# Two-FFN transformer layer with stick-breaking and dilated attention on one core

A Trainium2 kernel in raw Bass, and a series of changes to it. Each change is traced through the code, then its result is given.

The kernel runs one transformer layer on 512 positions: a half-step FFN, a mixer with stick-breaking and dilated attention, a gated output projection and a second half-step FFN. Weights stream as units through a four-slot ring; the scalar and vector engines split each into `w_hi` and `w_lo`, and the tensor engine forms three products per unit into one of four `acc` banks. In the mixer the scalar, vector and tensor engines walk the same list `MIX_STEPS`, which interleaves unit halves (`Ua`, `Ub`) with attention steps; a `fin` step turns a finished unit into its high and low operand copies. Each `fin` ends with one vector increment of `op_lo_done`, so the attention steps wait for a position in the unit order. Operand buffers of the stick-breaking pairs have two slots, released through `z_done` and `pv_done`.

## The inputs

The reference program's inputs, by name, type and shape:

~~~text
x: float32 [1, 512, 1024]
g_ffn1: float32 [1, 1024]
w1_a: float32 [1, 1024, 2816]
w3_a: float32 [1, 1024, 2816]
w2_a: float32 [1, 2816, 1024]
g_mix: float32 [1, 1024]
w_in: float32 [1, 1024, 4864]
b_gate: float32 [1, 2048]
w_sb_out: float32 [1, 512, 1024]
w_dil_out: float32 [1, 256, 1024]
w_o: float32 [1, 1024, 1024]
g_ffn2: float32 [1, 1024]
w1_b: float32 [1, 1024, 2816]
w3_b: float32 [1, 1024, 2816]
w2_b: float32 [1, 2816, 1024]
g_final: float32 [1024]
~~~

## The kernel

This version passes the check below. Parts that the changes do not touch are left out, as marked.

~~~python
from contextlib import ExitStack
import numpy as np
import concourse.bass as bass
from concourse import mybir
P = 128
SEQ = 512
D = 1024
KD = D // P
FF = 2816
NF = FF // P
CHUNKS = ((0, 8), (8, 8), (16, 6))
HD = 64
SB_PAIRS = 4
DL_PAIRS = 2
NG = 3
DIL = 4
BLK = SEQ // P
EPS = 1e-6
NEG = -1e30
RING = 4
FFN_UNITS = 3 * NF + 2
FFN_A = 0
MIX = 2 * NF + len(CHUNKS) * KD
MIX_UNITS = 3 * SB_PAIRS + (NG + 2) * DL_PAIRS
GATE = MIX + MIX_UNITS
END = GATE + KD
WO = END + 3 * KD
FFN_B = WO + KD
UNITS = FFN_B + 2 * NF + len(CHUNKS) * KD
DL_FILL = (2, 1, 2, 1, 2, 1, 2, 2, 1, 2, 1, 2, 1, 2, 1, 2)
START_STEPS = ([("x", 0)] + [("w", (u, 0)) for u in range(RING)] + [("x", k) for k in range(1, KD // 2)]
               + [("w", (0, 1)), ("sq", 0), ("sq", 1)] + [("x", k) for k in range(KD // 2, KD)]
               + [("sq", 2), ("w", (1, 1)), ("sq", 3), ("sq", 4), ("w", (2, 1)), ("sq", 5), ("sq", 6),
                  ("w", (3, 1)), ("sq", 7)])
END_COLS = ((0, 1024), (1024, 512), (1536, 256))
SB_BANKS = (((1, 0), (3, 384)), ((2, 0),), ((0, 0),))
SB_WIDTH = (512, 256, 512)
SB_AT = (0, 512, 768)
def chunk_base(base, c):
    return base + sum(2 * n + KD for _, n in CHUNKS[:c])
def unit_width(u):
    for base in (FFN_A, FFN_B):
        for c, (_, n) in enumerate(CHUNKS):
            at = chunk_base(base, c) + 2 * n
            if at <= u < at + KD:
                return n * P
    if END <= u < WO:
        return END_COLS[(u - END) % 3][1]
    return KD * P
def sb_block(i):
    for b, parts in enumerate(SB_BANKS):
        for blk, col in parts:
            if blk == i:
                return b, col
def mix_schedule():
    s = []
    held = []
    halves = [(half, u) for u in range(MIX, END) for half in ("Ua", "Ub")]
    def fill(n):
        for _ in range(n):
            half, u = halves.pop(0)
            s.append((half, u))
            if half == "Ua" and MIX < u <= GATE:
                s.append(("fin", u - 1))
            if half == "Ub" and u >= GATE:
                held.append(u)
        if ("dpv", 1) in s:
            while held:
                s.append(("gate", held.pop(0)))
    fill(2)
    s.append(("norm", 1))
    fill(4)
    s.append(("scores", 0))
    for h in range(2 * SB_PAIRS):
        wide = h // 2 == SB_PAIRS - 1
        fill(3 if wide else 2)
        if h:
            s.append(("y", h - 1))
        s.append(("suffix", h))
        fill(2 if wide else 1)
        s.append(("scores", h + 1) if h + 1 < 2 * SB_PAIRS else ("dscores", (0, 0)))
        s.append(("pv", h))
    blocks = [(j, r) for j in range(2 * DL_PAIRS) for r in range(DIL)]
    for n, (j, r) in enumerate(blocks):
        fill(DL_FILL[n] - 1)
        if n == 0:
            s.append(("y", 2 * SB_PAIRS - 1))
        if n + 1 < len(blocks):
            s.append(("dscores", blocks[n + 1]))
        s.append(("dadd", (j, r)))
        fill(1)
        if r == 0 and j:
            s.append(("dpv", j - 1))
        s.append(("dturn", (j, r)))
        s.append(("dlo", (j, r)))
        if r == 0 and j:
            s.append(("dy", j - 1))
    s.append(("dpv", 2 * DL_PAIRS - 1))
    fill(len(halves))
    s.append(("dy", 2 * DL_PAIRS - 1))
    return s
MIX_STEPS = mix_schedule()
FINS = [w for kind, w in MIX_STEPS if kind == "fin"]
def mix_kind(u):
    n = u - MIX
    if n < 3 * SB_PAIRS:
        return ("q", "k", "v")[n % 3], n // 3, 0
    n -= 3 * SB_PAIRS
    g = n % (NG + 2)
    return ("rq" if g < NG else ("rk", "rv")[g - NG]), n // (NG + 2), min(g, NG - 1)
ROPES = [u for u in FINS if mix_kind(u)[0] in ("rq", "rk")]
TURNED = [u for u in FINS if mix_kind(u)[0] in ("v", "rv")]
def build(nc, A, out):
    F32, F32R, BF16 = mybir.dt.float32, mybir.dt.float32r, mybir.dt.bfloat16
    ALU, ACT, AX = mybir.AluOpType, mybir.ActivationFunctionType, mybir.AxisListType
    ctx = ExitStack()
    with ctx:
        def sb(name, shape, dt=F32, where=ctx):
            return where.enter_context(nc.sbuf_tensor(name, shape, dt))
        def sem(name):
            return ctx.enter_context(nc.semaphore(name))
        x = sb("x", [P, KD, SEQ])
        xg_hi = sb("xg_hi", [P, KD, SEQ], F32R)
        xg_lo = sb("xg_lo", [P, KD, SEQ], F32R)
        w_raw = sb("w_raw", [P, RING, KD * P])
        w_hi = sb("w_hi", [P, RING, KD * P], F32R)
        w_lo = sb("w_lo", [P, RING, KD * P], F32R)
        rstd = sb("rstd", [P, SEQ])
# ... lines 129 to 158 left out
        with ExitStack() as mix:
            ys_hi = sb("ys_hi", [P, SB_PAIRS, SEQ], F32R, mix)
            ys_lo = sb("ys_lo", [P, SB_PAIRS, SEQ], F32R, mix)
            yd_hi = sb("yd_hi", [P, DL_PAIRS, SEQ], F32R, mix)
            yd_lo = sb("yd_lo", [P, DL_PAIRS, SEQ], F32R, mix)
            with ExitStack() as att:
                raw = sb("raw", [P, 2, SEQ], F32, att)
# ... lines 166 to 174 left out
                dq_lo, dk_hi, dk_lo, dv_hi, dv_lo = ([None, None] for _ in range(5))
                def dl_buffers(jp, where):
                    dq_hi[jp] = sb(f"dq_hi{jp}", [P, NG, SEQ], F32R, where)
                    dq_lo[jp] = sb(f"dq_lo{jp}", [P, NG, SEQ], F32R, where)
                    dk_hi[jp] = sb(f"dk_hi{jp}", [P, SEQ], F32R, where)
                    dk_lo[jp] = sb(f"dk_lo{jp}", [P, SEQ], F32R, where)
                    dv_hi[jp] = sb(f"dv_hi{jp}", [P, DIL, P], F32R, where)
                    dv_lo[jp] = sb(f"dv_lo{jp}", [P, DIL, P], F32R, where)
                with ExitStack() as s:
                    sq_hi = sb("sq_hi", [P, 2, SEQ], F32R, s)
# ... lines 185 to 197 left out
        acc = [ctx.enter_context(nc.psum_tensor(f"acc{i}", [P, SEQ], F32)) for i in range(RING)]
        pair_bank = ctx.enter_context(nc.psum_tensor("pair_bank", [P, 2 * SEQ], F32))
        bank = [pair_bank[:, 0:SEQ], pair_bank[:, SEQ:2 * SEQ]]
        bank += [ctx.enter_context(nc.psum_tensor(f"bank{i}", [P, SEQ], F32))[:] for i in (2, 3)]
# ... lines 202 to 232 left out
        op_hi_done = sem("op_hi_done")
        op_lo_done = sem("op_lo_done")
        z_done = sem("z_done")
        soft_step = sem("soft_step")
# ... lines 237 to 261 left out
        N_CONST = 9
        def half_cols(half):
            return slice(half * KD * P // 2, (half + 1) * KD * P // 2)
        def reads(u0, i):
            n = len([u for u in range(u0 % RING, u0, RING) if not MIX <= u < GATE])
            return n + i
        block = ctx.enter_context(nc.Block())
        @block.sync
        def _(sp):
            def load(u0, i, src):
                s = u0 % RING
                if u0 >= RING:
                    sp.wait_ge(wlo_done, 4 * i + (u0 - RING + 1))
                sp.dma_start(w_raw[:, s, 0:src.shape[-1]], src).then_inc(w_loaded[s], 16)
            def ffn(base, w13, w2, first):
                for c, (f0, n) in enumerate(CHUNKS):
                    u = chunk_base(base, c)
                    i0 = 0
                    if first and c == 0:
                        i0 = 1
                    if i0 == 1:
# ... lines 283 to 303 left out
            ffn(FFN_A, A["w13a"], A["w2a"], True)
            with sp.Fori(0, (MIX_UNITS - 2) // 4) as i:
                for j in range(4):
                    load(MIX + j, i, A["wmix"][4 * i + j])
            for u in range(GATE - 2, GATE):
                load(u, 0, A["wmix"][u - MIX])
            with sp.Fori(0, KD // 4) as i:
                for j in range(4):
                    load(GATE + j, i, A["wgate"][4 * i + j])
            with sp.Fori(0, KD // 4) as i:
                for j in range(12):
# ... lines 315 to 325 left out
        def _(act):
            def split_hi(u0, i, width):
                s = u0 % RING
                act.wait_ge(w_loaded[s], 16 * i + 16 * (u0 // RING + 1))
                act.wait_ge(unit_done, 4 * i + (u0 - RING + 1))
                act.activation(w_hi[:, s, 0:width], w_raw[:, s, 0:width], ACT.Copy).then_inc(whi_done, 1)
            def square(m, n):
                if m >= 3:
                    act.wait_ge(sum_done, (KD - 1) * n + m - 2)
                dst = sq[:, m % 2, :] if m else ssum[:]
                act.activation(dst, x[:, m, :], ACT.Square).then_inc(sq_done, 1)
            def rms(n):
                act.wait_ge(mean_done, n + 1)
                act.activation(mean[:], mean[:], ACT.Sqrt).then_inc(rms_done, 1)
            def up_pair(base, fbase, c, i, tail, n_norm=None):
                for j in (0, 1):
# ... lines 342 to 345 left out
                    for v in ahead:
                        split_hi(v, i, unit_width(v) if tail else KD * P)
                    if n_norm is not None and j == 0:
                        rms(n_norm)
                        act.preload_act_table_set("silu_and_others")
# ... lines 351 to 354 left out
            def ffn(base, fb, n_norm, n_next):
                for c, (f0, n) in enumerate(CHUNKS):
                    u = chunk_base(base, c)
                    lastpair = 1 if c == len(CHUNKS) - 1 else 0
                    lo = 1 if c == 0 else 0
                    if lo:
# ... lines 361 to 367 left out
                    for m in range(KD):
                        if u + m + 2 < UNITS:
                            split_hi(u + m + 2, 0, unit_width(u + m + 2))
                        if c == len(CHUNKS) - 1:
                            if m == 0:
                                act.preload_act_table_set("sqrt_and_others")
# ... lines 374 to 390 left out
            for kind, w in MIX_STEPS:
                if kind == "Ua":
                    split_hi(w + 2, 0, unit_width(w + 2))
                elif kind == "norm":
                    rms(w)
                    act.preload_act_table_set("natural_log_exp_and_others")
                elif kind == "gate":
                    act.wait_ge(acc_read[w % RING], reads(w, 0) + 1)
                    act.wait_ge(hbias_made, 1)
                    act.activation(gsb[:, w - GATE, :], gsb[:, w - GATE, :], ACT.Tanh, scale=0.5,
                                   bias=hbias[:, 0, w - GATE:w - GATE + 1]).then_inc(gate_done, 1)
                elif kind == "fin":
                    what, pair, g = mix_kind(w)
                    n = w - MIX
                    if what in "qk":
                        act.wait_ge(raw_done, n + 1)
                        dst = (sq_hi if what == "q" else sk_hi)[:, pair % 2, :]
                        src = raw[:, w % 2, :]
                    elif what in ("rq", "rk"):
                        act.wait_ge(rope_step, 2 * (ROPES.index(w) + 1))
                        dst = dq_hi[pair][:, g, :] if what == "rq" else dk_hi[pair][:]
                        src = roped[:]
                    else:
                        act.wait_ge(turned, TURNED.index(w) + 1)
                        if what == "v":
                            dst = sv_hi[:, pair % 2, :, :]
                            src = acc[w % RING][:].rearrange("p (b c) -> p b c", b=BLK)
                        else:
                            dst = dv_hi[pair][:]
                            src = acc[w % RING][:].rearrange("p (b c) -> p b c", b=DIL)
                    if what == "q" or what == "k":
                        if pair >= 2 and what == "q":
                            act.wait_ge(z_done, 3 * (2 * pair - 2))
                    if what == "v" and pair >= 2:
                        act.wait_ge(pv_done, 2 * pair - 2)
                    if what == "rq" and g == 0 and pair == 1:
                        act.wait_ge(pv_done, 2 * SB_PAIRS)
                    act.activation(dst, src, ACT.Copy).then_inc(op_hi_done, 1)
                elif kind == "scores":
                    for b in range(3):
                        t = 3 * w + b
                        e = ebuf[:, SB_AT[b]:SB_AT[b] + SB_WIDTH[b]]
                        act.wait_ge(z_done, t + 1)
                        if w:
                            act.wait_ge(a_split, 3 * (w - 1) + b + 1)
                        act.activation(e, bank[b][:, 0:SB_WIDTH[b]], ACT.Abs).then_inc(soft_step, 1)
                        act.wait_ge(soft_step, 3 * t + 1)
                        act.activation(e, e, ACT.Exp, scale=-1.0).then_inc(soft_step, 1)
                        act.wait_ge(soft_step, 3 * t + 2)
                        act.activation(e, e, ACT.Ln, bias=1.0).then_inc(soft_step, 1)
                elif kind == "suffix":
                    if w == 2 * SB_PAIRS - 1:
                        act.preload_act_table_set("exp_and_others")
                    for b in range(3):
# ... lines 445 to 451 left out
                elif kind == "dscores":
# ... lines 453 to 456 left out
                    if n == 0:
                        act.wait_ge(pv_done, 2 * SB_PAIRS)
                    act.activation(prob[:, n % 2, :], pair_bank[:, 0:6 * P], ACT.Exp,
                                   bias=stats[:, n % 2, 1:2], scale=HD ** -0.5,
                                   accum_out=stats[:, n % 2, 2:3]).then_inc(p_done, 1)
                elif kind == "dturn":
                    j, r = w
                    n = DIL * j + r
                    act.wait_ge(pt_turned, n + 1)
                    if r == 0 and j:
                        act.wait_ge(dpv_done, j)
                    act.activation(pT_hi[:, :, r * P:(r + 1) * P], bank[2].rearrange("p (b c) -> p b c", b=DIL),
# ... lines 469 to 487 left out
            for m in range(KD):
# ... lines 489 to 492 left out
                square(m, 2)
            ffn(FFN_B, NF, 2, 3)
            act.wait_ge(mean_done, 4)
            act.activation(col[:], col[:], ACT.Sqrt).then_inc(rms_done, 1)
        @block.vector
        def _(dve):
            def split_lo(u0, i, width):
                s = u0 % RING
                dve.wait_ge(whi_done, 4 * i + (u0 + 1))
                dve.wait_ge(unit_done, 4 * i + (u0 - RING + 1))
                dve.tensor_tensor(w_lo[:, s, 0:width], w_raw[:, s, 0:width], w_hi[:, s, 0:width].bitcast(F32),
                                  ALU.subtract).then_inc(wlo_done, 1)
            def prep(m, n):
                g = gains[:, n, m:m + 1]
                if n:
                    dve.tensor_scalar(xg_hi[:, m, :], x[:, m, :], g, None, ALU.mult).then_inc(xg_hi_done, 1)
                dve.wait_ge(xg_hi_done, KD * n + m + 1)
                dve.scalar_tensor_tensor(xg_lo[:, m, :], x[:, m, :], g, xg_hi[:, m, :].bitcast(F32),
                                         ALU.mult, ALU.subtract).then_inc(xg_lo_done, 1)
            def add_square(m, n):
                if m:
                    dve.wait_ge(sq_done, KD * n + m + 1)
                    if m > 1:
                        dve.wait_ge(sum_done, (KD - 1) * n + m - 1)
                    dve.tensor_tensor(ssum[:], ssum[:], sq[:, m % 2, :], ALU.add).then_inc(sum_done, 1)
            def norm(n):
                dve.wait_ge(sumsq_done, n + 1)
                dve.tensor_scalar(mean[:], bank[0], 1.0 / D, EPS, ALU.mult, ALU.add).then_inc(mean_done, 1)
                dve.wait_ge(rms_done, n + 1)
                dve.reciprocal(rstd[:], mean[:]).then_inc(rstd_done, 1)
                dve.wait_ge(rstd_done, n + 1)
            def up_pair(base, fbase, c, i, tail, n_norm=None):
                for j in (0, 1):
# ... lines 526 to 529 left out
                    for v in ahead:
                        split_lo(v, i, unit_width(v) if tail else KD * P)
                    if n_norm is not None and j == 0:
                        norm(n_norm)
                    for t, dst in ((0, gate), (1, up)):
# ... lines 535 to 543 left out
            def update_x(u, m, scale):
                s = u % RING
                dve.wait_ge(unit_done, u + 1)
                dve.scalar_tensor_tensor(x[:, m, :], acc[s][:], scale, x[:, m, :], ALU.mult,
                                         ALU.add).then_inc(acc_read[s], 1)
                return s, reads(u, 0)
            def ffn(base, fb, n_norm, n_next):
                for c, (f0, n) in enumerate(CHUNKS):
                    u = chunk_base(base, c)
                    lastpair = 1 if c == len(CHUNKS) - 1 else 0
                    lo = 1 if c == 0 else 0
                    if lo:
# ... lines 556 to 562 left out
                    for m in range(KD):
                        if u + m + 2 < UNITS:
                            split_lo(u + m + 2, 0, unit_width(u + m + 2))
                        s, before = update_x(u + m, m, 0.5)
                        if c == len(CHUNKS) - 1:
                            if n_next < 3:
                                dve.wait_ge(acc_read[s], before + 1)
# ... lines 570 to 572 left out
            def take_out(w):
                what, pair, g = mix_kind(w)
                if w - 2 >= MIX:
                    dve.wait_ge(op_lo_done, w - 2 - MIX + 1)
                dve.wait_ge(unit_done, w + 1)
                if what == "q":
                    dve.scalar_tensor_tensor(raw[:, w % 2, :], acc[w % RING][:], HD ** -0.5, rstd[:], ALU.mult,
                                             ALU.mult).then_inc(raw_done, 1)
# ... lines 581 to 606 left out
            for kind, w in MIX_STEPS:
# ... lines 608 to 620 left out
                elif kind == "fin":
# ... lines 622 to 625 left out
                    if what in "qk":
                        hi, lo = (sq_hi, sq_lo) if what == "q" else (sk_hi, sk_lo)
                        dve.wait_ge(op_hi_done, fin)
                        dve.tensor_tensor(lo[:, pair % 2, :], src, hi[:, pair % 2, :].bitcast(F32),
                                          ALU.subtract).then_inc(op_lo_done, 1)
                    elif what in ("rq", "rk"):
                        t = ROPES.index(w)
                        if t:
                            dve.wait_ge(op_lo_done, n)
                        dve.wait_ge(raw_done, fin)
                        dve.tensor_tensor(rope1[:], src, cos[:], ALU.mult).then_inc(rope_step, 1)
# ... lines 637 to 645 left out
                        dve.wait_ge(op_hi_done, fin)
                        dve.tensor_tensor(lo, roped[:], hi.bitcast(F32), ALU.subtract).then_inc(op_lo_done, 1)
                    elif what == "v":
                        dve.wait_ge(op_hi_done, fin)
                        dve.tensor_tensor(sv_lo[:, pair % 2, :, :],
                                          acc[w % RING][:].rearrange("p (b c) -> p b c", b=BLK),
                                          sv_hi[:, pair % 2, :, :].bitcast(F32), ALU.subtract).then_inc(op_lo_done, 1)
                    else:
                        dve.wait_ge(op_hi_done, fin)
                        dve.tensor_tensor(dv_lo[pair][:], acc[w % RING][:].rearrange("p (b c) -> p b c", b=DIL),
                                          dv_hi[pair][:].bitcast(F32), ALU.subtract).then_inc(op_lo_done, 1)
                elif kind == "scores":
                    for b in range(3):
# ... lines 659 to 661 left out
                        dve.scalar_tensor_tensor(ebuf[:, cols], bank[b][:, 0:SB_WIDTH[b]], 0.0, ebuf[:, cols],
                                                 ALU.max, ALU.add).then_inc(sp_step, 1)
                        dve.wait_ge(sp_step, 2 * t + 1)
                        if w:
# ... lines 666 to 685 left out
                elif kind == "dscores":
# ... lines 687 to 689 left out
                    dve.wait_ge(ds_done, n + 1)
                    dve.tensor_reduce(t[:, 0:1], pair_bank[:, 0:6 * P], AX.X, ALU.max).then_inc(max_step, 1)
                    dve.wait_ge(max_step, 2 * n + 1)
                    dve.tensor_scalar(t[:, 1:2], t[:, 0:1], -HD ** -0.5, None, ALU.mult).then_inc(max_step, 1)
# ... lines 694 to 746 left out
            for m in range(KD):
# ... lines 748 to 751 left out
                add_square(m, 2)
            ffn(FFN_B, NF, 2, 3)
            dve.wait_ge(sumsq_done, 4)
            dve.tensor_scalar(col[:], bank[2][:, 0:BLK], 1.0 / D, EPS, ALU.mult, ALU.add).then_inc(mean_done, 1)
# ... lines 756 to 766 left out
        def _(pool):
            pool.wait_ge(const_loaded, 16 * N_CONST)
            half = HD // 2
            for t, w in enumerate(ROPES):
                pool.wait_ge(raw_done, w - MIX + 1)
                if t:
                    pool.wait_ge(rope_step, 2 * t)
                for c in range(0, P, half):
                    to = c + half if c % HD == 0 else c - half
                    pool.tensor_tensor(rope2[to:to + half, :], raw[c:c + half, w % 2, :], sin[c:c + half, :],
                                       ALU.mult).then_inc(rotated, 1)
        @block.tensor
        def _(pe):
            def product(o, w_h, w_l, r_h, r_l, first, last, check=False):
                pe.matmul(o, w_h, r_h, start=first, stop=False, skip_group_check=check)
                pe.matmul(o, w_h, r_l, start=False, stop=False, skip_group_check=check)
                return pe.matmul(o, w_l, r_h, start=False, stop=last, skip_group_check=check)
            def bank_free(u0, i):
                last = u0 - RING
                if last < 0 and isinstance(i, int):
                    return
                if not MIX <= last < GATE:
                    pe.wait_ge(acc_read[u0 % RING], reads(u0, i))
                    return
                kind = mix_kind(last)[0]
                if kind in ("q", "k", "rq", "rk"):
                    pe.wait_ge(raw_done, last - MIX + 1)
                else:
                    pe.wait_ge(op_lo_done, last - MIX + 1)
            def unit(u0, i, rhs, ks, before=None, half=None):
                s = u0 % RING
                n = len(ks)
                lo, hi = {None: (0, n), 0: (0, n // 2), 1: (n // 2, n)}[half]
                if half != 1 or u0 < RING:
# ... lines 801 to 813 left out
            def norm(n):
                pe.wait_ge(sum_done, (KD - 1) * (n + 1))
                pe.matmul(bank[0], ones[:], ssum[:], start=True, stop=True).then_inc(sumsq_done, 1)
# ... lines 817 to 850 left out
            for kind, w in MIX_STEPS:
                if kind == "Ua":
                    unit(w, 0, xg, K8, (lambda k: pe.wait_ge(xg_lo_done, KD + k + 1)) if w == MIX else None, half=0)
                elif kind == "Ub":
                    unit(w, 0, xg, K8, (lambda k: pe.wait_ge(xg_lo_done, KD + k + 1)) if w == MIX else None, half=1)
                elif kind == "norm":
                    norm(w)
                elif kind == "fin":
                    what, pair, g = mix_kind(w)
                    if what not in ("v", "rv"):
                        continue
                    pe.wait_ge(raw_done, w - MIX + 1)
                    for b in range(BLK):
                        mm = pe.transpose(acc[w % RING][:, b * P:(b + 1) * P], raw[:, w % 2, b * P:(b + 1) * P],
                                          identf[:])
                    mm.then_inc(turned, 1)
                elif kind == "scores":
                    hp, a = w // 2, w % 2
                    rows = slice(HD * a, HD * a + HD)
                    pe.wait_ge(op_lo_done, 3 * hp + 2)
                    if w == 0:
                        pe.wait_ge(mean_done, 2)
                        pe.wait_ge(consts_made, 3)
                        pe.wait_ge(const_loaded, 16 * N_CONST)
                    for b, parts in enumerate(SB_BANKS):
                        if w:
                            pe.wait_ge(a_done, 3 * (w - 1) + b + 1)
                        for n, (i, col) in enumerate(parts):
                            o = bank[b][:, col:col + SEQ - P * i]
                            ks = slice(P * i, P * i + P)
                            product(o, sk_hi[rows, hp % 2, ks], sk_lo[rows, hp % 2, ks],
                                    sq_hi[rows, hp % 2, P * i:SEQ], sq_lo[rows, hp % 2, P * i:SEQ],
                                    n == 0, False, True)
                        for i, col in parts:
                            mm = pe.matmul(bank[b][:, col:col + P], identb[:], mask_sb[:], start=False, stop=False,
                                           skip_group_check=True)
                        mm.then_inc(z_done, 1)
                elif kind == "suffix":
                    for b, parts in enumerate(SB_BANKS):
                        need = (2, 2, 3)[b]
                        pe.wait_ge(sp_split, 3 * w + need)
                        for i, col in parts:
                            for j in range(i, BLK):
                                bj, cj = sb_block(j)
                                at = slice(SB_AT[bj] + cj, SB_AT[bj] + cj + SEQ - P * j)
                                o = bank[b][:, col + P * (j - i):col + SEQ - P * i]
                                m = tri if i == j else negones
                                pe.matmul(o, m[:], spA_hi[:, at], start=False, stop=False, skip_group_check=True)
                                mm = pe.matmul(o, m[:], spA_lo[:, at], start=False, stop=True, skip_group_check=True)
                        mm.then_inc(suffix_done, 1)
                elif kind == "pv":
                    hp = w // 2
                    pe.wait_ge(op_lo_done, 3 * hp + 3)
                    pe.wait_ge(a_split, 3 * w + 3)
                    if w:
                        pe.wait_ge(ys_done, w)
                    for i in range(BLK):
                        b, col = sb_block(i)
                        at = slice(SB_AT[b] + col, SB_AT[b] + col + SEQ - P * i)
                        mm = product(bank[3][:, P * i:SEQ], sv_hi[:, hp % 2, i, :], sv_lo[:, hp % 2, i, :],
                                     spA_hi[:, at], spA_lo[:, at], i == 0, i == BLK - 1, True)
                    mm.then_inc(pv_done, 1)
                elif kind == "dscores":
                    j, r = w
                    jp, n = j // 2, DIL * j + r
                    rows = slice(HD * (j % 2), HD * (j % 2) + HD)
                    own = slice(r * P, (r + 1) * P)
                    pe.wait_ge(op_lo_done, 3 * SB_PAIRS + (NG + 2) * jp + NG + 1)
                    if n:
                        pe.wait_ge(p_done, n)
                    else:
                        pe.wait_ge(a_done, 6 * SB_PAIRS)
                    product(bank[0], dq_hi[jp][rows, 0, own], dq_lo[jp][rows, 0, own], dk_hi[jp][rows, :],
                            dk_lo[jp][rows, :], True, False, True)
                    for g in (1, 2):
                        product(bank[1][:, (g - 1) * P:g * P], dq_hi[jp][rows, g, own], dq_lo[jp][rows, g, own],
                                dk_hi[jp][rows, own], dk_lo[jp][rows, own], g == 1, False, True)
                    pe.matmul(bank[0], identb[:], mask_g0[:, r, :], start=False, stop=True, skip_group_check=True)
                    pe.matmul(bank[1][:, 0:2 * P], identb[:], mask_g12[:], start=False, stop=True,
                              skip_group_check=True).then_inc(ds_done, 1)
                elif kind == "dturn":
                    j, r = w
                    n = DIL * j + r
                    pe.wait_ge(p_step, 4 * n + 4)
                    if n:
                        pe.wait_ge(pt_split, n)
                    for b in range(DIL):
                        mm = pe.transpose(bank[2][:, b * P:(b + 1) * P], prob[:, n % 2, b * P:(b + 1) * P], identf[:])
                    mm.then_inc(pt_turned, 1)
                elif kind == "dpv":
                    jp = w // 2
                    pe.wait_ge(op_lo_done, 3 * SB_PAIRS + (NG + 2) * (jp + 1))
                    pe.wait_ge(pt_split, DIL * (w + 1))
                    if w:
                        pe.wait_ge(yd_done, w)
                    else:
                        pe.wait_ge(ys_done, 2 * SB_PAIRS)
                    for b in range(DIL):
                        mm = product(bank[3], dv_hi[jp][:, b, :], dv_lo[jp][:, b, :],
                                     pT_hi[:, b, :], pT_lo[:, b, :], b == 0, b == DIL - 1)
                    mm.then_inc(dpv_done, 1)
            ys = lambda k: (ys_hi[:, k, :], ys_lo[:, k, :])
            yd = lambda k: (yd_hi[:, k, :], yd_lo[:, k, :])
            with pe.Fori(0, KD // 4) as i:
                for j in range(0, 12, 3):
                    unit(END + j, 3 * i, xg, K8)
                    if j == 0:
                        pe.wait_ge(ys_done, 2 * SB_PAIRS)
                        pe.wait_ge(yd_done, 2 * DL_PAIRS)
                    unit(END + j + 1, 3 * i, ys, K8[0:SB_PAIRS])
                    unit(END + j + 2, 3 * i, yd, K8[0:DL_PAIRS])
            for m in range(KD):
                unit(WO + m, 0, lambda k: (mg_hi[:, k, :], mg_lo[:, k, :]), K8,
                     (lambda k: pe.wait_ge(mg_lo_done, k + 1)) if m == 0 else None)
            ffn(FFN_B, NF, 2)
            for part_sum, sm, count in ((ssum[:], sum_done, 3 * (KD - 1) + KD - 2), (sq[:, (KD - 1) % 2, :], sq_done, 4 * KD)):
                pe.wait_ge(sm, count)
                for b in range(BLK):
                    last = sm is sq_done and b == BLK - 1
                    mm = pe.matmul(bank[2][:, b:b + 1], part_sum[:, b * P:(b + 1) * P], ones[:, 0:1],
                                   start=sm is sum_done and b == 0, stop=last, skip_group_check=True)
            mm.then_inc(sumsq_done, 1)
            for b in range(BLK):
# ... lines 974 to 977 left out
def constants():
# ... lines 979 to 989 left out
    def bf16_bits(v):
        return (np.asarray(v, np.float32).view(np.uint32) >> 16).astype(np.uint16)
    return {
        "cos": np.cos(ang.astype(np.float64)).astype(np.float32)[row],
        "sin": np.sin(ang.astype(np.float64)).astype(np.float32)[row] * sign.astype(np.float32),
        "identf": np.eye(P, dtype=np.float32),
        "trif": -(i[:, None] >= i[None, :]).astype(np.float32),
        "identb": bf16_bits(np.eye(P)),
        "mask_sb": bf16_bits(np.where(i[:, None] < i[None, :], 0.0, NEG)),
        "mask_g0": bf16_bits(np.where(ok0, 0.0, NEG)).reshape(P, DIL, SEQ),
        "mask_g12": bf16_bits(np.where(ok12, 0.0, NEG)),
    }
def kernel(**inputs):
    import concourse.bacc as bacc
    from concourse.bass_utils import run_bass_kernel_spmd
    a = {k: np.asarray(v) for k, v in inputs.items()}
    def units(w):
        k, m = w.shape
        return w.reshape(k // P, P, m // P, P).transpose(2, 1, 0, 3).reshape(m // P, P, k)
    def pairs(w1, w3):
        return np.stack([units(w1), units(w3)], 1).reshape(2 * NF, P, D)
    win = units(a["w_in"][0])
    SBT, DQT = SB_PAIRS, NG * DL_PAIRS
    order = []
    for hp in range(SB_PAIRS):
        order += [hp, SBT + hp, 2 * SBT + hp]
    dq, dk = 3 * SBT, 3 * SBT + DQT
    for jp in range(DL_PAIRS):
        order += [dq + DL_PAIRS * g + jp for g in range(NG)] + [dk + jp, dk + DL_PAIRS + jp]
    gate0 = dk + 2 * DL_PAIRS
    wend = np.concatenate([win[gate0 + KD:gate0 + 2 * KD], units(a["w_sb_out"][0]),
                           units(a["w_dil_out"][0])], 2)
    cols = lambda v: v.reshape(-1, P).T
    arrays = {
        "xT": a["x"][0].T.reshape(KD, P, SEQ).transpose(1, 0, 2),
        "gains": np.stack([cols(a[n].reshape(-1)) for n in ("g_ffn1", "g_mix", "g_ffn2", "g_final")], 1),
        "bias": cols(a["b_gate"][0]).reshape(P, 2, KD),
        "w13a": pairs(a["w1_a"][0], a["w3_a"][0]), "w2a": units(a["w2_a"][0]),
        "w13b": pairs(a["w1_b"][0], a["w3_b"][0]), "w2b": units(a["w2_b"][0]),
        "wmix": win[order], "wgate": win[gate0:gate0 + KD], "wend": wend, "wo": units(a["w_o"][0]),
    }
    arrays.update(constants())
    arrays = {k: np.ascontiguousarray(v) for k, v in arrays.items()}
    nc = bacc.Bacc("TRN2", target_bir_lowering=False, num_devices=1)
    A = {n: nc.dram_tensor("in_" + n, v.shape, mybir.dt.from_np(v.dtype), kind="ExternalInput").ap()
         for n, v in arrays.items()}
    out = nc.dram_tensor("out", (P, KD, SEQ), mybir.dt.float32, kind="ExternalOutput").ap()
    build(nc, A, out)
    r = run_bass_kernel_spmd(nc, [{"in_" + n: v for n, v in arrays.items()}], core_ids=[0])
    y = r.results[0]["out"]
    return np.ascontiguousarray(y.transpose(1, 0, 2).reshape(1, D, SEQ).transpose(0, 2, 1))
~~~

## The check

Each version is built for the chip and then run in the instruction-level simulator with its race detector on. The run must end, and the outputs must be finite and agree with the reference within bounds. A version can fail by a data race (a PSUM bank conflict among them), a semaphore race, a deadlock, NaN or inf, wrong values, a read of memory that it has not written, or a refusal by the build. The simulator fills memory that was never written with NaN and refuses most reads of bytes that still belong to an earlier tile.

## Change 1, to the kernel above

~~~diff
--- before.py
+++ after.py
@@ -18,16 +18,20 @@
 EPS = 1e-6
 NEG = -1e30
 RING = 4
-FFN_UNITS = 3 * NF + 2
+MIX_ORDER = ([("q", 0, 0), ("k", 0, 0), ("v", 0, 0), ("q", 1, 0), ("k", 1, 0), ("v", 1, 0), ("rk", 0, 0),
+              ("q", 2, 0), ("k", 2, 0), ("v", 2, 0), ("rq", 0, 0), ("rq", 0, 1), ("q", 3, 0), ("k", 3, 0),
+              ("rq", 0, 2), ("v", 3, 0), ("rv", 0, 0)]
+             + [("rk", 1, 0)] + [("rq", 1, g) for g in range(NG)] + [("rv", 1, 0)])
 FFN_A = 0
 MIX = 2 * NF + len(CHUNKS) * KD
-MIX_UNITS = 3 * SB_PAIRS + (NG + 2) * DL_PAIRS
+MIX_UNITS = len(MIX_ORDER)
 GATE = MIX + MIX_UNITS
 END = GATE + KD
 WO = END + 3 * KD
 FFN_B = WO + KD
 UNITS = FFN_B + 2 * NF + len(CHUNKS) * KD
-DL_FILL = (2, 1, 2, 1, 2, 1, 2, 2, 1, 2, 1, 2, 1, 2, 1, 2)
+SB_FILL = ((2, 1), (2, 1), (3, 1), (3, 2), (3, 1), (3, 1), (2, 2), (1, 1))
+DL_FILL = (1, 1, 2, 1, 2, 1, 2, 2, 1, 2, 1, 2, 1, 2, 1, 2)
 START_STEPS = ([("x", 0)] + [("w", (u, 0)) for u in range(RING)] + [("x", k) for k in range(1, KD // 2)]
                + [("w", (0, 1)), ("sq", 0), ("sq", 1)] + [("x", k) for k in range(KD // 2, KD)]
                + [("sq", 2), ("w", (1, 1)), ("sq", 3), ("sq", 4), ("w", (2, 1)), ("sq", 5), ("sq", 6),
@@ -72,12 +76,11 @@
     fill(4)
     s.append(("scores", 0))
     for h in range(2 * SB_PAIRS):
-        wide = h // 2 == SB_PAIRS - 1
-        fill(3 if wide else 2)
+        fill(SB_FILL[h][0])
         if h:
             s.append(("y", h - 1))
         s.append(("suffix", h))
-        fill(2 if wide else 1)
+        fill(SB_FILL[h][1])
         s.append(("scores", h + 1) if h + 1 < 2 * SB_PAIRS else ("dscores", (0, 0)))
         s.append(("pv", h))
     blocks = [(j, r) for j in range(2 * DL_PAIRS) for r in range(DIL)]
@@ -102,12 +105,9 @@
 MIX_STEPS = mix_schedule()
 FINS = [w for kind, w in MIX_STEPS if kind == "fin"]
 def mix_kind(u):
-    n = u - MIX
-    if n < 3 * SB_PAIRS:
-        return ("q", "k", "v")[n % 3], n // 3, 0
-    n -= 3 * SB_PAIRS
-    g = n % (NG + 2)
-    return ("rq" if g < NG else ("rk", "rv")[g - NG]), n // (NG + 2), min(g, NG - 1)
+    return MIX_ORDER[u - MIX]
+def through(*units):
+    return max(MIX_ORDER.index(u) for u in units) + 1
 ROPES = [u for u in FINS if mix_kind(u)[0] in ("rq", "rk")]
 TURNED = [u for u in FINS if mix_kind(u)[0] in ("v", "rv")]
 def build(nc, A, out):
@@ -423,7 +423,7 @@
                             act.wait_ge(z_done, 3 * (2 * pair - 2))
                     if what == "v" and pair >= 2:
                         act.wait_ge(pv_done, 2 * pair - 2)
-                    if what == "rq" and g == 0 and pair == 1:
+                    if n == through(("rv", 0, 0)):
                         act.wait_ge(pv_done, 2 * SB_PAIRS)
                     act.activation(dst, src, ACT.Copy).then_inc(op_hi_done, 1)
                 elif kind == "scores":
@@ -867,7 +867,7 @@
                 elif kind == "scores":
                     hp, a = w // 2, w % 2
                     rows = slice(HD * a, HD * a + HD)
-                    pe.wait_ge(op_lo_done, 3 * hp + 2)
+                    pe.wait_ge(op_lo_done, through(("q", hp, 0), ("k", hp, 0)))
                     if w == 0:
                         pe.wait_ge(mean_done, 2)
                         pe.wait_ge(consts_made, 3)
@@ -900,7 +900,7 @@
                         mm.then_inc(suffix_done, 1)
                 elif kind == "pv":
                     hp = w // 2
-                    pe.wait_ge(op_lo_done, 3 * hp + 3)
+                    pe.wait_ge(op_lo_done, through(("v", hp, 0)))
                     pe.wait_ge(a_split, 3 * w + 3)
                     if w:
                         pe.wait_ge(ys_done, w)
@@ -915,7 +915,7 @@
                     jp, n = j // 2, DIL * j + r
                     rows = slice(HD * (j % 2), HD * (j % 2) + HD)
                     own = slice(r * P, (r + 1) * P)
-                    pe.wait_ge(op_lo_done, 3 * SB_PAIRS + (NG + 2) * jp + NG + 1)
+                    pe.wait_ge(op_lo_done, through(("rq", jp, NG - 1), ("rk", jp, 0)))
                     if n:
                         pe.wait_ge(p_done, n)
                     else:
@@ -939,7 +939,7 @@
                     mm.then_inc(pt_turned, 1)
                 elif kind == "dpv":
                     jp = w // 2
-                    pe.wait_ge(op_lo_done, 3 * SB_PAIRS + (NG + 2) * (jp + 1))
+                    pe.wait_ge(op_lo_done, through(("rv", jp, 0)))
                     pe.wait_ge(pt_split, DIL * (w + 1))
                     if w:
                         pe.wait_ge(yd_done, w)
@@ -1010,13 +1010,9 @@
         return np.stack([units(w1), units(w3)], 1).reshape(2 * NF, P, D)
     win = units(a["w_in"][0])
     SBT, DQT = SB_PAIRS, NG * DL_PAIRS
-    order = []
-    for hp in range(SB_PAIRS):
-        order += [hp, SBT + hp, 2 * SBT + hp]
-    dq, dk = 3 * SBT, 3 * SBT + DQT
-    for jp in range(DL_PAIRS):
-        order += [dq + DL_PAIRS * g + jp for g in range(NG)] + [dk + jp, dk + DL_PAIRS + jp]
-    gate0 = dk + 2 * DL_PAIRS
+    first = {"q": 0, "k": SBT, "v": 2 * SBT, "rq": 3 * SBT, "rk": 3 * SBT + DQT, "rv": 3 * SBT + DQT + DL_PAIRS}
+    order = [first[what] + DL_PAIRS * g + pair for what, pair, g in MIX_ORDER]
+    gate0 = first["rv"] + DL_PAIRS
     wend = np.concatenate([win[gate0 + KD:gate0 + 2 * KD], units(a["w_sb_out"][0]),
                            units(a["w_dil_out"][0])], 2)
     cols = lambda v: v.reshape(-1, P).T
~~~

The change reorders the mixer's projection units through a `MIX_ORDER` table, respaces the fills with `SB_FILL` and `DL_FILL`, and derives the host weight order and the `op_lo_done` counts from the table. Two things are to be checked: whether every `fin` that `scores`, `pv`, `dscores` and `dpv` wait for is issued ahead of them, and whether pair 1's first write to the `dl_buffers` follows the last `pv`.

`fill` appends `("fin", u - 1)` with the `Ua` of unit `u`, so table position n, counted from 0, gets its `fin` at half 2n + 3. `scores` 0, 2, 4 and 6 wait for 2, 5, 9 and 14, whose last `fin` goes out at halves 5, 11, 19 and 29; `SB_FILL` puts these steps after halves 6, 12, 21 and 29. `pv` 0, 2, 4 and 6 wait for 3, 6, 10 and 16: halves 7, 13, 21, 33 against 9, 16, 25, 33. `dscores` wants 15 and 21 (halves 31, 43 against 35, 46), `dpv` 17 and 22 (35, 45 against 42, 54). Every `fin` is ahead of its consumer.

Pair 1's first table entry is `("rk", 1, 0)` at position 17, and `through(("rv", 0, 0))` is 17. So `if n == through(("rv", 0, 0)):` makes that copy wait for `pv_done` 8, one per head. Its `fin` goes out at half 37, behind `pv` 7 after half 35, so the wait closes no circle, and the later pair 1 copies follow it on the scalar queue.

Verdict: it passes the check.

Result: the version passed the check.

## Change 2, on top of change 1

~~~diff
--- before.py
+++ after.py
@@ -64,7 +64,7 @@
         for _ in range(n):
             half, u = halves.pop(0)
             s.append((half, u))
-            if half == "Ua" and MIX < u <= GATE:
+            if MIX < u <= GATE and half == ("Ub" if MIX_ORDER[u - 1 - MIX][0] in ("rq", "rk") else "Ua"):
                 s.append(("fin", u - 1))
             if half == "Ub" and u >= GATE:
                 held.append(u)
@@ -915,7 +915,7 @@
                     jp, n = j // 2, DIL * j + r
                     rows = slice(HD * (j % 2), HD * (j % 2) + HD)
                     own = slice(r * P, (r + 1) * P)
-                    pe.wait_ge(op_lo_done, through(("rq", jp, NG - 1), ("rk", jp, 0)))
+                    pe.wait_ge(op_lo_done, 3 * SB_PAIRS + (NG + 2) * jp + NG + 1)
                     if n:
                         pe.wait_ge(p_done, n)
                     else:
~~~

The change issues the `fin` of each `rq` and `rk` unit after the next unit's second half, and returns the `dscores` wait on `op_lo_done` to a closed formula. Two things are to be checked: whether that formula covers the `rq` and `rk` units of both pairs under `MIX_ORDER`, and whether every `fin` it counts still precedes its `dscores` in `MIX_STEPS`.

The formula `3 * SB_PAIRS + (NG + 2) * jp + NG + 1` is 16 for pair 0 and 21 for pair 1. In `MIX_ORDER` pair 0's `rk` and `rq` units stand at positions 6, 10, 11 and 14, counted from 0, so the last is the fifteenth increment of `op_lo_done`; 16 adds only `("v", 3, 0)`. Pair 1's stand at 17 to 20, and the last is increment 21. Both pairs are covered.

A unit of another kind still gets its `fin` with the next unit's `Ua`, at half 2n + 3; an `rq` or `rk` unit gets it with the next `Ub`, at half 2n + 4. That keeps the `fin` steps in table order. Pair 0 needs position 15, whose `fin` goes out at half 33, and `dscores` (0, 0) is appended after half 35. That `v` copy waits for `pv_done` 4, and `pv` 3 stands after half 21. Pair 1 needs position 20 at half 44, and `dscores` (2, 0) comes after half 46. The last `fin` of each count stands ahead of the tensor engine's wait in `MIX_STEPS`.

Verdict: it passes the check.

Result: the version passed the check.

## Change 3, on top of change 1

~~~diff
--- before.py
+++ after.py
@@ -900,7 +900,7 @@
                         mm.then_inc(suffix_done, 1)
                 elif kind == "pv":
                     hp = w // 2
-                    pe.wait_ge(op_lo_done, through(("v", hp, 0)))
+                    pe.wait_ge(op_lo_done, 3 * hp + 3)
                     pe.wait_ge(a_split, 3 * w + 3)
                     if w:
                         pe.wait_ge(ys_done, w)
@@ -915,7 +915,7 @@
                     jp, n = j // 2, DIL * j + r
                     rows = slice(HD * (j % 2), HD * (j % 2) + HD)
                     own = slice(r * P, (r + 1) * P)
-                    pe.wait_ge(op_lo_done, through(("rq", jp, NG - 1), ("rk", jp, 0)))
+                    pe.wait_ge(op_lo_done, 3 * SB_PAIRS + (NG + 2) * jp + NG + 1)
                     if n:
                         pe.wait_ge(p_done, n)
                     else:
~~~

The change replaces the table-derived `op_lo_done` counts in the tensor engine's `pv` and `dscores` steps with the arithmetic formulas of the earlier order. Two things are to be checked: whether `3 * hp + 3` covers the `v` unit of every pair before `pv` reads `sv_hi` and `sv_lo`, and whether the `dscores` count covers both pairs' `rq` and `rk` units and is reached without deadlock.

The `v` units stand at positions 2, 5, 9 and 15 of `MIX_ORDER`, so their low copies are increments 3, 6, 10 and 16 of `op_lo_done`. `3 * hp + 3` gives 3, 6, 9 and 12. For pair 3 the tensor engine passes 12 with four increments missing; `scores` 7 just before it waits only for 14. `pv` 6 also waits for `a_split` 21, three per step, but the `fin` of `("v", 3, 0)` at half 33 stands behind `suffix` 6. The scalar copy into `sv_hi[:, 1, :, :]` waits for `pv_done` 4, which guards `pv` 0 to 3 alone. Nothing orders it before the reads of slot 1 by `pv` 6, which can still find pair 1's values.

Pair 2 is one increment short as well, but its `fin`, at half 21, stands ahead of `suffix` 4, whose `a_split` 15 `pv` 4 awaits.

The `dscores` counts are 16 and 21, against last units at increments 15 and 21; their `fin` steps go out at halves 33 and 43, ahead of `dscores` after 35 and 46. That place holds; the read and write of `sv_hi` race.

Verdict: it fails with a data race.

Result: the version failed with a data race.

~~~text
RaceCondition: Single-core race (core 0)
WRITE(sv_hi) without proper synchronization with prior op READ(sv_hi) which is PE instruction #2340, but this WRITE is only synchronized with PE instructions through #2322.
Prior Instruction I-6177 :  PE Matmult out=[dt.float32@bank3_set:[[512, 128], [1, 512]]] in=[dt.float32r@spA_lo_set+768:[[1280, 128], [1, 512]], dt.float32r@sv_hi_set+512:[[1024, 128], [1, 128]]] start_tensor_calc=False stop_tensor_calc=False tile_size=(128, 128) tile_position=(0, 0) 
Current Instruction I-1399 : ACT Activation wait:S[pv_done]>=4 out=[dt.float32r@sv_hi_set+512:[[1024, 128], [1, 512]]] in=[dt.float32@acc3_set:[[512, 128], [1, 512]], 0, 1, 0] func=ActivationFunctionType.Copy  update:S[op_hi_done]++1
~~~

## Change 4, on top of change 2

~~~diff
--- before.py
+++ after.py
@@ -915,7 +915,7 @@
                     jp, n = j // 2, DIL * j + r
                     rows = slice(HD * (j % 2), HD * (j % 2) + HD)
                     own = slice(r * P, (r + 1) * P)
-                    pe.wait_ge(op_lo_done, 3 * SB_PAIRS + (NG + 2) * jp + NG + 1)
+                    pe.wait_ge(op_lo_done, through(("rq", jp, NG - 1), ("rk", jp, 0)))
                     if n:
                         pe.wait_ge(p_done, n)
                     else:
@@ -939,7 +939,7 @@
                     mm.then_inc(pt_turned, 1)
                 elif kind == "dpv":
                     jp = w // 2
-                    pe.wait_ge(op_lo_done, through(("rv", jp, 0)))
+                    pe.wait_ge(op_lo_done, 3 * SB_PAIRS + (NG + 2) * (jp + 1))
                     pe.wait_ge(pt_split, DIL * (w + 1))
                     if w:
                         pe.wait_ge(yd_done, w)
@@ -1010,9 +1010,13 @@
         return np.stack([units(w1), units(w3)], 1).reshape(2 * NF, P, D)
     win = units(a["w_in"][0])
     SBT, DQT = SB_PAIRS, NG * DL_PAIRS
-    first = {"q": 0, "k": SBT, "v": 2 * SBT, "rq": 3 * SBT, "rk": 3 * SBT + DQT, "rv": 3 * SBT + DQT + DL_PAIRS}
-    order = [first[what] + DL_PAIRS * g + pair for what, pair, g in MIX_ORDER]
-    gate0 = first["rv"] + DL_PAIRS
+    order = []
+    for hp in range(SB_PAIRS):
+        order += [hp, SBT + hp, 2 * SBT + hp]
+    dq, dk = 3 * SBT, 3 * SBT + DQT
+    for jp in range(DL_PAIRS):
+        order += [dq + DL_PAIRS * g + jp for g in range(NG)] + [dk + jp, dk + DL_PAIRS + jp]
+    gate0 = dk + 2 * DL_PAIRS
     wend = np.concatenate([win[gate0 + KD:gate0 + 2 * KD], units(a["w_sb_out"][0]),
                            units(a["w_dil_out"][0])], 2)
     cols = lambda v: v.reshape(-1, P).T
~~~

The change derives the `dscores` count from `MIX_ORDER`, writes the `dpv` count as a formula, and builds the host's `order` and `gate0` with the earlier loops. Two things are to be checked: whether `3 * SB_PAIRS + (NG + 2) * (jp + 1)` covers each pair's `rv` unit, and whether each block of `wmix` holds the weights of the unit that `mix_kind` names at that position.

`3 * SB_PAIRS + (NG + 2) * (jp + 1)` is 17 for pair 0 and 22 for pair 1. The `rv` units stand at positions 16 and 21 of `MIX_ORDER`, counted from 0, so they are increments 17 and 22. Their `fin` steps go out at halves 35 and 45, ahead of `dpv` 0 after half 42 and `dpv` 2 after half 54. The `dscores` counts, 15 and 21, also end on the last `rq` unit of each pair. The waits hold.

`load(MIX + j, i, A["wmix"][4 * i + j])` puts block p of `wmix` into unit p, and `mix_kind` returns `MIX_ORDER[u - MIX]`. The loops build `order` as 0, 4, 8, 1, 5, 9, 2, 6, 10, 3, 7, 11, 12, 14, 16, 18, 20, 13, 15, 17, 19, 21. At position 6 the kernel takes the unit as `("rk", 0, 0)`, whose block is 18, but receives block 2, the `q` weights of pair 2. Position 7 receives the `k` weights of pair 2 for `("q", 2, 0)`. Only positions 0 to 5, 14, 16 and 21 agree; `gate0` stays 22. Thirteen projections use another unit's weights, so the output is finite but wrong.

Verdict: it gives wrong values.

Result: the version gave wrong values.

~~~text
output 0 (1, 512, 1024): relative error 4.436e-01 (under 2e-2 is asked for); farthest at (0, 4, 997): 1.1744252443313599 for -1.1924574375152588
~~~

## Change 5, on top of change 1

~~~diff
--- before.py
+++ after.py
@@ -867,7 +867,7 @@
                 elif kind == "scores":
                     hp, a = w // 2, w % 2
                     rows = slice(HD * a, HD * a + HD)
-                    pe.wait_ge(op_lo_done, through(("q", hp, 0), ("k", hp, 0)))
+                    pe.wait_ge(op_lo_done, 3 * hp + 2)
                     if w == 0:
                         pe.wait_ge(mean_done, 2)
                         pe.wait_ge(consts_made, 3)
~~~

The change replaces the table-derived `op_lo_done` count in the tensor engine's `scores` step with `3 * hp + 2`. Two things are to be checked: whether that count covers both the `q` and the `k` unit of every pair at their positions in `MIX_ORDER`, and whether slot `hp % 2` of `sk_hi` and `sk_lo` is fully rewritten for pairs 2 and 3 before `product` reads it.

`3 * hp + 2` gives 2, 5, 8 and 11. In `MIX_ORDER` the `q` and `k` units are increments 1 and 2, 4 and 5, 8 and 9, 13 and 14 of `op_lo_done`. Pairs 0 and 1 are covered. Pair 2 misses `k`, but the tensor engine's `fin` of `("v", 2, 0)`, just ahead of `scores` 4, has waited for `raw_done` 10. Pair 3 has no such wait in front of it: 11 is reached with `("rq", 0, 0)`, two increments before `("q", 3, 0)`.

The vector engine writes `sq_lo[:, 1, :]` for that unit after `op_hi_done` 13, as increment 13. `scores` 6 begins with block 1 of bank 0, and the second matmul of `product` reads `sq_lo[rows, 1, 128:512]`. The unit's `fin` at half 27 precedes `scores` 6 after half 29 in `MIX_STEPS`, but that is issue order on another engine, and the wait stops short of it.

Slot 1 of `sk_hi` and `sk_lo` is the second fault: `("k", 3, 0)` is increment 14, also beyond 11. Its scalar copy waits for `raw_done` 14, which the vector engine raises behind the write of `sq_lo`, so the write of `sq_lo` is the earlier one; its read races.

Verdict: it fails with a data race.

Result: the version failed with a data race.

~~~text
RaceCondition: Single-core race (core 0)
READ(sq_lo) without proper synchronization with prior op WRITE(sq_lo) which is DVE instruction #366, but this READ is only synchronized with DVE instructions through #364.
Prior Instruction I-2944 : DVE TensorTensor wait:S[op_hi_done]>=13 out=[dt.float32r@sq_lo_set+512:[[1024, 128], [1, 512]]] in=[dt.float32@raw_set:[[1024, 128], [1, 512]], dt.float32@sq_hi_set+512:[[1024, 128], [1, 512]]] op=AluOpType.subtract  update:S[op_lo_done]++1
Current Instruction I-6041 :  PE Matmult out=[dt.float32@pair_bank_set:[[1024, 128], [1, 384]]] in=[dt.float32r@sq_lo_set+640:[[1024, 64], [1, 384]], dt.float32r@sk_hi_set+640:[[1024, 64], [1, 128]]] start_tensor_calc=False stop_tensor_calc=False tile_size=(64, 128) tile_position=(0, 0) 
~~~

## Change 6, on top of change 2

~~~diff
--- before.py
+++ after.py
@@ -423,7 +423,7 @@
                             act.wait_ge(z_done, 3 * (2 * pair - 2))
                     if what == "v" and pair >= 2:
                         act.wait_ge(pv_done, 2 * pair - 2)
-                    if n == through(("rv", 0, 0)):
+                    if what == "rq" and g == 0 and pair == 1:
                         act.wait_ge(pv_done, 2 * SB_PAIRS)
                     act.activation(dst, src, ACT.Copy).then_inc(op_hi_done, 1)
                 elif kind == "scores":
@@ -867,7 +867,7 @@
                 elif kind == "scores":
                     hp, a = w // 2, w % 2
                     rows = slice(HD * a, HD * a + HD)
-                    pe.wait_ge(op_lo_done, through(("q", hp, 0), ("k", hp, 0)))
+                    pe.wait_ge(op_lo_done, 3 * hp + 2)
                     if w == 0:
                         pe.wait_ge(mean_done, 2)
                         pe.wait_ge(consts_made, 3)
@@ -915,7 +915,7 @@
                     jp, n = j // 2, DIL * j + r
                     rows = slice(HD * (j % 2), HD * (j % 2) + HD)
                     own = slice(r * P, (r + 1) * P)
-                    pe.wait_ge(op_lo_done, 3 * SB_PAIRS + (NG + 2) * jp + NG + 1)
+                    pe.wait_ge(op_lo_done, through(("rq", jp, NG - 1), ("rk", jp, 0)))
                     if n:
                         pe.wait_ge(p_done, n)
                     else:
~~~

The change moves the scalar engine's `pv_done` wait to pair 1's first `rq` unit, sets the `scores` wait to `3 * hp + 2`, and derives the `dscores` count from `MIX_ORDER`. Two things are to be checked: whether the write of `dk_hi[1]` is ordered after the last `pv`, and whether the `scores` count covers the `q` and `k` units of every pair.

`("rk", 1, 0)` stands at position 17 and `("rq", 1, 0)` at 18, so the copy into `dk_hi[1]` now comes one `fin` ahead of the moved wait. On the scalar engine, however, `dscores` (0, 0), after half 35, already executes `act.wait_ge(pv_done, 2 * SB_PAIRS)` under `if n == 0:`. The `fin` of position 17 goes out at half 38. The Trainium skill (PSUM — Partial Sum Buffer) states that the scalar queue is strict FIFO, so this write follows all eight `pv` steps. That place holds.

`3 * hp + 2` gives 2, 5, 8 and 11, while the `k` units are increments 2, 5, 9 and 14 of `op_lo_done`. Pair 2 misses `k` by one, but the `fin` of `("v", 2, 0)` makes the tensor engine wait for `raw_done` 10 before `scores` 4. For pair 3 the count 11 ends at `("rq", 0, 0)`; `("q", 3, 0)` is increment 13. Its vector write of `sq_lo[:, 1, :]` is issued at half 27, and `scores` 6, after half 29, reads `sq_lo[rows, 1, 128:512]` in the second matmul of `product` with no wait reaching that write. The read races.

Verdict: it fails with a data race.

Result: the version failed with a data race.

~~~text
RaceCondition: Single-core race (core 0)
READ(sq_lo) without proper synchronization with prior op WRITE(sq_lo) which is DVE instruction #366, but this READ is only synchronized with DVE instructions through #363.
Prior Instruction I-2944 : DVE TensorTensor wait:S[op_hi_done]>=13 out=[dt.float32r@sq_lo_set+512:[[1024, 128], [1, 512]]] in=[dt.float32@raw_set:[[1024, 128], [1, 512]], dt.float32@sq_hi_set+512:[[1024, 128], [1, 512]]] op=AluOpType.subtract  update:S[op_lo_done]++1
Current Instruction I-6041 :  PE Matmult out=[dt.float32@pair_bank_set:[[1024, 128], [1, 384]]] in=[dt.float32r@sq_lo_set+640:[[1024, 64], [1, 384]], dt.float32r@sk_hi_set+640:[[1024, 64], [1, 128]]] start_tensor_calc=False stop_tensor_calc=False tile_size=(64, 128) tile_position=(0, 0) 
~~~

## Change 7, to the kernel above

~~~diff
--- before.py
+++ after.py
@@ -27,7 +27,8 @@
 WO = END + 3 * KD
 FFN_B = WO + KD
 UNITS = FFN_B + 2 * NF + len(CHUNKS) * KD
-DL_FILL = (2, 1, 2, 1, 2, 1, 2, 2, 1, 2, 1, 2, 1, 2, 1, 2)
+SB_FILL = ((2, 1), (2, 1), (3, 1), (3, 2), (3, 1), (3, 1), (2, 2), (1, 1))
+DL_FILL = (1, 1, 2, 1, 2, 1, 2, 2, 1, 2, 1, 2, 1, 2, 1, 2)
 START_STEPS = ([("x", 0)] + [("w", (u, 0)) for u in range(RING)] + [("x", k) for k in range(1, KD // 2)]
                + [("w", (0, 1)), ("sq", 0), ("sq", 1)] + [("x", k) for k in range(KD // 2, KD)]
                + [("sq", 2), ("w", (1, 1)), ("sq", 3), ("sq", 4), ("w", (2, 1)), ("sq", 5), ("sq", 6),
~~~

The change adds an `SB_FILL` table and lowers the first entry of `DL_FILL` from 2 to 1, with `mix_schedule` otherwise as printed. Two things are to be checked: whether every `fin` that `dscores` and `dpv` wait for still precedes them in `MIX_STEPS`, and whether the closing `fill(len(halves))` still issues every remaining half and held `gate` step exactly once.

`mix_schedule` never reads `SB_FILL`, so the stick-breaking loop issues 6 + 6 × 3 + 2 × 5 = 34 halves before `dscores` (0, 0). A unit at position n, counted from 0, gets its `fin` at half 2n + 3. `dscores` waits for 16, then 21: the `fin` steps of positions 15 and 20 go out at halves 33 and 43, and `dscores` (2, 0) now stands after half 45. `dpv` waits for 17, then 22: halves 35 and 45, against `dpv` 0 after half 41 and `dpv` 2 after half 53. All precede their waits.

`halves` holds 60 entries, two for each of 30 units. `DL_FILL` now sums to 24, so 58 are out when the closing `fill(len(halves))` issues the two halves of unit 97. Each `Ub` of units 90 to 97 appends its unit to `held` once, and `held.pop(0)` removes it once. `("dpv", 1)` is appended after half 47, so each later `fill` empties `held`, and the last does so after the `Ub` of unit 97. Eight `gate` steps are issued, one per unit.

Verdict: it passes the check.

Result: the version passed the check.
